# A change to a kernel

A Trainium2 kernel in raw Bass. Each change is traced through the code before it is run; then its result is given, and at the end why.

## The inputs

From the reference program:

~~~python
D_MODEL = 1024
BATCH = 1
SEQ = 2048
DEPTH = 1
DEC_BATCH = 1
DEC_SEQ = 512
PAST_LEN = 128
MIX_WIDTH = D_MODEL
RET_WIDTH = MIX_WIDTH // 2
RET_HEADS = 4
RET_DK = RET_WIDTH // RET_HEADS
RET_DV = RET_WIDTH // RET_HEADS
RET_CHUNK = 128
MLA_HEADS = 8
MLA_D_NOPE = 64
MLA_D_ROPE = 32
MLA_D_V = (MIX_WIDTH - RET_WIDTH) // MLA_HEADS
MLA_Q_LORA = D_MODEL // 4
MLA_KV_LORA = D_MODEL // 8
MLA_BLOCK_Q = 128
N_EXPERTS = 16
EXPERT_FF = D_MODEL
EC_CAPACITY_FACTOR = 2
ROPE_BASE = 10000.0
LN_EPS = 1e-5
RMS_EPS = 1e-6
DN_ALPHA = (2.0 * DEPTH) ** 0.25
DN_BETA = (8.0 * DEPTH) ** -0.25
IN_COLS = 4 * RET_WIDTH + MLA_Q_LORA + MLA_KV_LORA + MLA_D_ROPE
kernel_name = "hymba_retnet_mla_ec_moe_encoder"
_drawn_inputs = setup_inputs
def setup_inputs(seed: int = 0) -> dict:
    key = jax.random.key(seed)
    ks = jax.random.split(key, 24)
    f32 = jnp.float32
    nrm = lambda k, shape, scale: jax.random.normal(k, shape, f32) * scale
    decay_base = jnp.asarray(np.log(2.0 ** (5 + np.arange(RET_HEADS)) - 1.0), f32)
    return {
        "x_prompt": nrm(ks[0], (BATCH, SEQ, D_MODEL), 1.0),
        "x_sample": nrm(ks[1], (DEC_BATCH, DEC_SEQ, D_MODEL), 1.0),
        "w_in": nrm(ks[2], (DEPTH, D_MODEL, IN_COLS), D_MODEL ** -0.5),
        "ret_decay_fwd": decay_base[None] + nrm(ks[3], (DEPTH, RET_HEADS), 0.1),
        "ret_decay_bwd": decay_base[None] + nrm(ks[4], (DEPTH, RET_HEADS), 0.1),
        "ret_gn_w": 1.0 + nrm(ks[5], (DEPTH, RET_WIDTH), 0.01),
        "mla_q_norm_w": 1.0 + nrm(ks[6], (DEPTH, MLA_Q_LORA), 0.01),
        "mla_w_uq": nrm(ks[7], (DEPTH, MLA_Q_LORA, MLA_HEADS * (MLA_D_NOPE + MLA_D_ROPE)), MLA_Q_LORA ** -0.5),
        "mla_kv_norm_w": 1.0 + nrm(ks[8], (DEPTH, MLA_KV_LORA), 0.01),
        "mla_w_ukv": nrm(ks[9], (DEPTH, MLA_KV_LORA, MLA_HEADS * (MLA_D_NOPE + MLA_D_V)), MLA_KV_LORA ** -0.5),
        "mla_out_norm_w": 1.0 + nrm(ks[10], (DEPTH, MLA_HEADS * MLA_D_V), 0.01),
        "w_out": nrm(ks[11], (DEPTH, MIX_WIDTH, D_MODEL), MIX_WIDTH ** -0.5 * DN_BETA),
        "ln1_w": 1.0 + nrm(ks[12], (DEPTH, D_MODEL), 0.01),
        "ln1_b": nrm(ks[13], (DEPTH, D_MODEL), 0.01),
        "w_router": nrm(ks[14], (DEPTH, D_MODEL, N_EXPERTS), D_MODEL ** -0.5),
        "w_gate": nrm(ks[15], (DEPTH, N_EXPERTS, D_MODEL, EXPERT_FF), D_MODEL ** -0.5),
        "w_up": nrm(ks[16], (DEPTH, N_EXPERTS, D_MODEL, EXPERT_FF), D_MODEL ** -0.5),
        "w_down": nrm(ks[17], (DEPTH, N_EXPERTS, EXPERT_FF, D_MODEL), EXPERT_FF ** -0.5 * DN_BETA),
        "ln2_w": 1.0 + nrm(ks[18], (DEPTH, D_MODEL), 0.01),
        "ln2_b": nrm(ks[19], (DEPTH, D_MODEL), 0.01),
    }
def setup_inputs(seed=0):
    import zlib
    import numpy as np
    out = dict(_drawn_inputs(seed))
    spreads = {}
    factors = {'ret_gn_w': 8.0,
     'mla_q_norm_w': 8.0,
     'mla_kv_norm_w': 7.296,
     'mla_out_norm_w': 8.0,
     'ln1_w': 4.835,
     'ln1_b': 5.082,
     'ln2_w': 5.783,
     'ln2_b': 5.681}
    for name, (base, spread) in spreads.items():
        noise = np.random.default_rng([zlib.crc32(name.encode()), seed]).standard_normal(out[name].shape)
        drawn = base * np.exp(spread * noise) if base else spread * noise
        out[name] = __import__('jax').numpy.asarray(drawn.astype(out[name].dtype))
    for name, factor in factors.items():
        out[name] = (out[name] * factor).astype(out[name].dtype)
    return out
~~~

## The kernel

This version passes the check below. Parts that the changes do not touch are left out, as marked.

~~~python
from contextlib import ExitStack
import concourse.bass as bass
from concourse import mybir
F32 = mybir.dt.float32
F32R = mybir.dt.float32r
BF16 = mybir.dt.bfloat16
I32 = mybir.dt.int32
ALU = mybir.AluOpType
ACT = mybir.ActivationFunctionType
AX = mybir.AxisListType.X
P = 128
D = 1024
DK = D // P
SEQ_P, SEQ_S = 2048, 512
T = SEQ_P + SEQ_S
NT = T // P
NTP = SEQ_P // P
RH, RD = 4, 128
RW = RH * RD
QL, KVL, KR = 256, 128, 32
LAT = QL + KVL + KR
MH, MN, MV = 8, 64, 64
E, FF = 16, 1024
# ... lines 24 to 34 left out
def wait_from_one(eng, sem, n):
    if isinstance(n, int) and n <= 0:
        return
    eng.wait_ge(sem, n)
def wait_apart(eng, sem, n, passed):
    eng.wait_ge(sem, n).then_inc(passed, 1)
# ... lines 41 to 46 left out
class Core:
# ... lines 48 to 51 left out
    def sem(self, name):
        self.counted.append(self.nc.alloc_semaphore(name))
        return self.counted[-1]
# ... lines 55 to 58 left out
def setup_phase(c, ctx):
# ... lines 60 to 68 left out
    const_in, ln_steps, exps, tables = (c.sem(n) for n in ("const_in", "ln_steps", "exp_steps", "tables"))
    with ExitStack() as ph:
# ... lines 71 to 74 left out
        with nc.Block() as block:
            @block.sync
            def _(sp):
                sp.dma_start(c.const[:], d["consts"]).then_inc(const_in, 16)
                sp.dma_start(x[:, 0:RH], d["ret_decay_fwd"].partition_broadcast(P)).then_inc(const_in, 16)
                sp.dma_start(x[:, RH:2 * RH], d["ret_decay_bwd"].partition_broadcast(P)).then_inc(const_in, 16)
            @block.vector
            def _(v):
# ... lines 83 to 120 left out
            def _(a):
                a.wait_ge(ln_steps, 2)
                a.activation(e[:], tmp[:], ACT.Exp).then_inc(exps, 1)
                a.wait_ge(ln_steps, 2 + 5 + 20 + 3 + 2 * RH + 5)
                a.activation(arg[:], arg[:], ACT.Exp).then_inc(exps, 1)
                a.activation(arg2[:], arg2[:], ACT.Exp).then_inc(exps, 1)
def split_weights(c, ph, name, src, hi, lo, width, n_stage=2):
    stage = [ph.enter_context(c.nc.sbuf_tensor(f"{name}_stage{b}", [P, width], F32)) for b in range(n_stage)]
    loaded = [c.sem(f"{name}_loaded{b}") for b in range(n_stage)]
    hi_made, lo_made = c.sem(name + "_hi_made"), c.sem(name + "_lo_made")
# ... lines 131 to 135 left out
    def make_hi(a):
        for k in range(DK):
            a.wait_ge(loaded[k % n_stage], 16 * (k // n_stage + 1))
            a.activation(hi[:, k, :], stage[k % n_stage][:], ACT.Copy).then_inc(hi_made, 1)
# ... lines 140 to 145 left out
def retention_forward_phase(c):
    nc, d = c.nc, c.d
    W = 3 * RW
    with ExitStack() as ph:
# ... lines 150 to 161 left out
        kT = sb("kT", [P, RH, P])
# ... lines 163 to 166 left out
        x_in = [c.sem(f"a_x_in{b}") for b in range(2)]
        rec_out = [c.sem(f"a_rec_out{b}") for b in range(2)]
# ... lines 169 to 171 left out
        s = {n: c.sem("a_" + n) for n in names}
        ps = c.psum
# ... lines 174 to 190 left out
        with nc.Block() as block:
            @block.sync
            def _(sp):
                for b in range(2):
                    sp.dma_start(x[b][:], rows[b]).then_inc(x_in[b], 16)
                    sp.dma_start(rt[b][:].rearrange("p a n -> p (a n)"), rope_rows[b]).then_inc(x_in[b], 16)
                load_w(sp)
                def slot(t, b):
                    before, now, after = edge(t)
                    if not isinstance(t, int) or 0 < t < NT - 1:
                        sp.wait_ge(s["x_turned"], t)
                        sp.wait_ge(s["k_rotated"], t)
                        sp.dma_start(x[1 - b][:], rows[t + 1]).then_inc(x_in[1 - b], 16)
                        sp.dma_start(rt[1 - b][:].rearrange("p a n -> p (a n)"), rope_rows[t + 1]
                                     ).then_inc(x_in[1 - b], 16)
                    if before:
                        sp.wait_ge(s["o_made"], t)
                        sp.wait_ge(s["kvb_copied"], t)
                        sp.wait_ge(s["qT_copied"], t)
                        sp.dma_start(d["rec"][t - 1], rec[1 - b][:].rearrange("p a h e -> p (a h e)")
                                     ).then_inc(rec_out[1 - b], 16)
                per_tile(sp, slot)
                for b in range(2):
                    sp.wait_ge(rec_out[b], 16 * (NT // 2))
            @block.tensor
            def _(pe):
# ... lines 217 to 284 left out
            def _(a):
                w_make_hi(a)
                def take_x_hi(t, b):
                    a.wait_ge(s["x_turned"], t + 1)
                    a.activation(x_hi[b][:].rearrange("p k n -> p (k n)"),
                                 ps[:, 0:2, :].rearrange("p a n -> p (a n)"), ACT.Copy).then_inc(s["x_hi_made"], 1)
                def slot(t, b):
                    before, now, after = edge(t)
                    o = 1 - b
                    if before:
                        a.wait_ge(s["qk_turned"], t)
                        if not isinstance(t, int) or t >= 3:
                            a.wait_ge(rec_out[o], t * 8 - (16 if b == 0 else 8))
                        a.activation(rec[o][:, 0, :, :], ps[:, 5, :].rearrange("p (h e) -> p h e", h=RH), ACT.Copy
                                     ).then_inc(s["qT_copied"], 1)
                        a.activation(flat(kT[:]), ps[:, 6, :], ACT.Copy).then_inc(s["kT_copied"], 1)
                        a.wait_ge(s["kv_made"], t)
                        a.activation(flat(rec[o][:, 1, :, :]), ps[:, 6, :], ACT.Copy).then_inc(s["kvb_copied"], 1)
                    if after:
                        take_x_hi(t + 1, o)
                    if now:
                        a.wait_ge(s["v_projected"], t + 1)
                        a.activation(flat(v_[b][:]), ps[:, B_V, :], ACT.Copy).then_inc(s["v_copied"], 1)
                take_x_hi(0, 0)
                per_tile(a, slot)
            @block.vector
            def _(v):
# ... lines 312 to 372 left out
def retention_backward_phase(c, latents):
    nc, d = c.nc, c.d
    W0, W = 3 * RW, RW + LAT
    cq_hi, cq_lo, ckv_hi, ckv_lo, krT = latents
    PREP0 = 5
    LAST = NT + 5
    d["kn"] = nc.dram_tensor("kn", (2, MH * MN, T), F32, kind="Internal").ap()
    d["kr"] = nc.dram_tensor("kr", (2, KR, T), F32, kind="Internal").ap()
    d["qn"] = nc.dram_tensor("qn", (2, MH * MN, T), F32, kind="Internal").ap()
    d["qr"] = nc.dram_tensor("qr", (2, MH * KR, T), F32, kind="Internal").ap()
    d["v"] = nc.dram_tensor("v", (2, NT, P, MH * MV), F32, kind="Internal").ap()
    with ExitStack() as ph:
# ... lines 385 to 404 left out
        x_hi = [cq_hi[:, 1, b * D:(b + 1) * D].rearrange("p (k n) -> p k n", k=DK) for b in range(2)]
        x_lo = [cq_lo[:, 1, b * D:(b + 1) * D].rearrange("p (k n) -> p k n", k=DK) for b in range(2)]
        cq_ring = [[[t[:, 0, k * D + b * 512:k * D + (b + 1) * 512] for t in (cq_hi, cq_lo)] for b in range(2)]
                   for k in range(2)]
        ckv_ring = [[t[:, b * 512:(b + 1) * 512] for t in (ckv_hi, ckv_lo)] for b in range(2)]
# ... lines 410 to 415 stand in the diff
        NRAW = 14
        x_in = [c.sem(f"b_x_in{b}") for b in range(2)]
        rt_in = [c.sem(f"b_rt_in{b}") for b in range(4)]
        rec_in = [c.sem(f"b_rec_in{b}") for b in range(2)]
        ret_out = [c.sem(f"b_ret_out{b}") for b in range(2)]
# ... lines 421 to 427 stand in the diff
                 "state_zeroed w_hi_made w_lo_made filled rope_turned pair_hi_made pair_lo_made rope_summed").split()
        s = {n: c.sem("b_" + n) for n in names}
        ps = c.psum
# ... lines 431 to 442 left out
        pair_no = {key: n for n, key in enumerate([key for key in all_items if key[1] != "r"])}
        def uq_parts(k, dst):
# ... lines 445 to 447 left out
            for g in range(2):
                hh = h + g
                parts.append((src[:, g, :, 0:MN], dst[:, :, hh * MN:(hh + 1) * MN]))
                for a in range(2):
# ... lines 452 to 457 stand in the diff
                def load_x(u):
                    sp.dma_start(x[u % 2][:], rows[tile(u)]).then_inc(x_in[u % 2], 16)
# ... lines 460 to 464 left out
                def load_raw(k):
                    wait_from_one(sp, s["w_lo_made"], k - 2)
                    if k < DK:
                        dst, src = raw[k % 3], w_rows[k]
                    elif k < DK + 2:
                        dst, src = raw[k % 3][:, 0:512], d["w_ukv"][:, 512 * (k - DK):512 * (k - DK + 1)]
                    else:
                        h = 2 * (k - DK - 2)
                        dst = raw[k % 3][:, 0:512].rearrange("p (h n) -> p h n", h=2)
                        src = d["w_uq"][h:h + 2].rearrange("h p k n -> p h (k n)")
                    sp.dma_start(dst, src).then_inc(raw_in[k % 3], 16)
# ... lines 476 to 484 left out
                def store_pair(u, what):
# ... lines 486 to 488 left out
                    n = pair_no[u, what]
                    if what == "V":
                        dst = d["v"][:, 4 * tb + step].rearrange("a p n -> p a n")
                    elif what == "R":
                        dst = d["qr"][:, P * (step // 2):P * (step // 2 + 1), cols].rearrange("a p n -> p a n")
                    else:
                        dst = d["kn" if what == "K" else "qn"][:, P * step:P * (step + 1), cols].rearrange(
# ... lines 496 to 502 stand in the diff
                load_raw(1)
                load_raw(2)
# ... lines 505 to 508 left out
                for u in range(LAST):
# ... lines 510 to 539 left out
                    if u >= PREP0:
                        for what in ("V", "K", "Q"):
                            store_pair(u, what)
                store_pair(LAST - 1, "R")
# ... lines 544 to 551 stand in the diff
                    pe.wait_ge(x_in[u % 2], 16 * (u // 2 + 1))
                    wait_from_one(pe, s["x_hi_made"], u)
                    wait_from_one(pe, s["x_lo_made"], u)
# ... lines 555 to 565 left out
                def project_lat(u, half):
# ... lines 567 to 570 left out
                    if half == 1:
                        ins.then_inc(s["lat_projected"], 1)
                def prepare(u, what):
# ... lines 574 to 576 left out
                    if n >= 2:
# ... lines 578 to 580 left out
                        else:
                            pe.wait_ge(s["pair_lo_made"], pair_no[u2, what2] + 1)
# ... lines 583 to 644 left out
            def _(a):
                def split_hi(k):
                    a.wait_ge(raw_in[k % 3], 16 * (k // 3 + 1))
                    if k < DK:
                        a.activation(w_hi[:, k, :], raw[k % 3], ACT.Copy).then_inc(s["w_hi_made"], 1)
                    elif k < DK + 2:
                        h4 = k - DK
                        src = raw[k % 3][:, 0:512].rearrange("p (h a e) -> p a h e", h=4, a=2)
                        dst = ckv_hi[:, D:2 * D].rearrange("p (a h e) -> p a h e", a=2, h=MH)[:, :, 4 * h4:4 * h4 + 4, :]
                        for z in range(2):
                            ins = a.activation(dst[:, z], src[:, z], ACT.Copy)
                        ins.then_inc(s["w_hi_made"], 1)
                    else:
                        for src, dst in uq_parts(k, uq_hi):
                            ins = a.activation(dst, src, ACT.Copy)
                        ins.then_inc(s["w_hi_made"], 1)
                def take_x_hi(u):
                    a.wait_ge(s["x_turned"], u + 1)
                    a.activation(x_hi[u % 2].rearrange("p k n -> p (k n)"),
                                 ps[:, 0:2, :].rearrange("p a n -> p (a n)"), ACT.Copy).then_inc(s["x_hi_made"], 1)
# ... lines 665 to 673 stand in the diff
                        take_x_hi(0)
                for u in range(LAST):
                    now, before, after, prep = u < NT, 1 <= u <= NT, u + 1 < NT, u >= PREP0
                    b = u % 2
                    if prep:
                        take_hi(u, "V")
# ... lines 680 to 686 left out
                    if before:
# ... lines 688 to 694 left out
                        for k in range(3):
                            dst = (cq_ring[k][i % 2] if k < 2 else ckv_ring[i % 2])[0][:, cols]
# ... lines 697 to 706 left out
                    if now:
                        a.wait_ge(s["lat_projected"], u + 1)
# ... lines 709 to 716 left out
                        split_hi(DK + 2 * u)
                        split_hi(DK + 2 * u + 1)
# ... lines 719 to 727 stand in the diff
                    v.wait_ge(s["w_hi_made"], k + 1)
                    if k < DK:
                        v.tensor_tensor(w_lo[:, k, :], raw[k % 3], w_hi[:, k, :].bitcast(F32), ALU.subtract
                                        ).then_inc(s["w_lo_made"], 1)
                    elif k < DK + 2:
                        h4 = k - DK
                        src = raw[k % 3][:, 0:512].rearrange("p (h a e) -> p a h e", h=4, a=2)
                        his, los = (t[:, D:2 * D].rearrange("p (a h e) -> p a h e", a=2, h=MH)[:, :, 4 * h4:4 * h4 + 4, :]
# ... lines 736 to 739 left out
                    else:
                        for (src, hi), (_, lo) in zip(uq_parts(k, uq_hi), uq_parts(k, uq_lo)):
                            ins = v.tensor_tensor(lo, src, hi.bitcast(F32), ALU.subtract)
                        ins.then_inc(s["w_lo_made"], 1)
                def take_x_lo(u):
                    v.wait_ge(s["x_hi_made"], u + 1)
                    v.tensor_tensor(x_lo[u % 2].rearrange("p k n -> p (k n)"),
                                    ps[:, 0:2, :].rearrange("p a n -> p (a n)"),
                                    x_hi[u % 2].rearrange("p k n -> p (k n)").bitcast(F32), ALU.subtract
                                    ).then_inc(s["x_lo_made"], 1)
# ... lines 750 to 756 stand in the diff
                ins.then_inc(s["state_zeroed"], 1)
                for k in range(DK):
# ... lines 759 to 761 left out
                for u in range(LAST):
# ... lines 763 to 791 left out
                    if before:
# ... lines 793 to 802 left out
                        v.tensor_tensor(kr[1 - b][:, 1, :], ps[0:KR, 5, 3 * P:4 * P], kr[1 - b][:, 0, :].bitcast(F32),
                                        ALU.subtract).then_inc(s["kr_lo_made"], 1)
# ... lines 805 to 845 left out
                    if prep:
                        i, step = preps(u)
                        n = (u - PREP0) // 2
                        what = kinds(step)[3]
                        v.wait_ge(s["filled"], item_no[u, what] + 1)
                        if step == 0:
                            v.wait_ge(cos_sin_in[i % 2], 128 * (i // 2 + 1))
                        if step % 2 == 0:
                            if n >= 1:
                                v.wait_ge(s["pair_hi_made"], pair_no[u - 1, "R"] + 1)
                                v.wait_ge(s["pair_lo_made"], pair_no[u - 1, "R"] + 1)
                            v.tensor_tensor(turned1, ps[:, 6 + item_no[u, what] % 2, :], cos_sin[i % 2][:, 0, :],
                                            ALU.mult).then_inc(s["rope_turned"], 1)
                        else:
                            wait_from_one(v, s["rope_summed"], n)
                            v.tensor_tensor(turned2[:], ps[:, 6 + item_no[u, what] % 2, :], cos_sin[i % 2][:, 1, :],
                                            ALU.mult).then_inc(s["rope_turned"], 1)
                            v.wait_ge(s["rope_turned"], u - PREP0 + 1)
# ... lines 864 to 870 stand in the diff
UNITS = 4 * 8 + 2
BLOCK_OF = [j // 8 for j in range(SLOTS)]
PREP_MISC = 2 * NB + 3 + 1
def key_tile(j):
    return 2 * (j % 8) if j < 32 else NTP + 2 * (j - 32)
def head_plan():
    units = [[] for _ in range(SLOTS)]
    misc = [[] for _ in range(SLOTS)]
# ... lines 879 to 902 left out
def attention_phase(c, latents):
    nc, d = c.nc, c.d
    ps = c.psum
    KQ = MN + KR
# ... lines 907 to 910 left out
    with ExitStack() as ph:
        sb = lambda n, s, dt=F32: ph.enter_context(nc.sbuf_tensor(n, s, dt))
        qT = [(sb(f"qT_hi{b}", [P, T], F32R), sb(f"qT_lo{b}", [P, T], F32R)) for b in range(2)]
        kT = [(latents[0][:, b, :], latents[1][:, b, :]) for b in range(2)]
        vals = [(sb(f"v_hi{b}", [P, NT, MV + 1], F32R), sb(f"v_lo{b}", [P, NT, MV + 1], F32R)) for b in range(2)]
# ... lines 916 to 920 left out
        mx, den = sb("mx", [P, 8]), sb("den", [P, 4])
        mx4 = [sb(f"mx4_{b}", [P, 4]) for b in range(2)]
        hi_in = [c.sem(f"m_hi_in{b}") for b in range(2)]
        lo_in = [c.sem(f"m_lo_in{b}") for b in range(2)]
        v_in = [c.sem(f"m_v_in{b}") for b in range(2)]
        o_out = [c.sem(f"m_o_out{b}") for b in range(2)]
        names = ("constant_rows scored hi_made raw_made lo_made mixed unit_scored unit_reduced mx4_made row_turned row_made "
                 "oT_made out_turned den_made o_made").split()
        s = {n: c.sem("m_" + n) for n in names}
        NBH = NB * MH
        def block_no(g):
            return (g // SLOTS) * NB + BLOCK_OF[g % SLOTS]
# ... lines 933 to 939 left out
                bank7.append(("out", out_slot[g]))
        def wait_bank7(eng, what, n):
            k = bank7.index((what, n))
# ... lines 943 to 948 stand in the diff
                def load(h):
                    b = h % 2
                    for w, arrived in ((0, hi_in), (1, lo_in)):
                        rows = slice(MN * h, MN * (h + 1))
                        sp.dma_start(kT[b][w][0:MN, :].bitcast(F32), d["kn"][w, rows, :]).then_inc(arrived[b], 16)
                        sp.dma_start(qT[b][w][0:MN, :].bitcast(F32), d["qn"][w, rows, :]).then_inc(arrived[b], 16)
                        sp.dma_start(qT[b][w][MN:KQ, :].bitcast(F32), d["qr"][w, KR * h:KR * (h + 1), :]).then_inc(arrived[b], 16)
                        if h < 2:
                            sp.dma_start(kT[b][w][MN:KQ, :].bitcast(F32), d["kr"][w]).then_inc(arrived[b], 16)
                    for w in range(2):
                        sp.dma_start(vals[b][w][:, :, 0:MV].bitcast(F32), d["v"][w, :, :, MV * h:MV * (h + 1)].rearrange("t p e -> p t e")
                                     ).then_inc(v_in[b], 16)
                load(0)
                load(1)
                for n, (g0, h, qb) in enumerate(starts):
                    if qb == 0 and 1 <= h < MH - 1:
                        sp.wait_ge(s["scored"], h * SLOTS)
                        sp.wait_ge(s["mixed"], h * SLOTS)
                        load(h + 1)
                    sp.wait_ge(s["o_made"], n + 1)
                    sp.dma_start(d["o"][4 * qb:4 * qb + 4, :, h, :].rearrange("t p e -> p t e"), o[n % 2][:]
                                 ).then_inc(o_out[n % 2], 16)
                for b in range(2):
                    sp.wait_ge(o_out[b], 16 * NBH // 2)
            def arrivals(h):
                return 64 + (h // 2) * 48
            @block.tensor
            def _(pe):
                def unit(n):
                    h, j = n // SLOTS, n % SLOTS
# ... lines 979 to 991 stand in the diff
                    h, j = g // SLOTS, g % SLOTS
                    b, qb = h % 2, BLOCK_OF[j]
                    if j % 8 == 0:
                        pe.wait_ge(s["row_made"], block_no(g) + 1)
# ... lines 996 to 1002 stand in the diff
                        rows = slice((key_tile(j) + z) * P, (key_tile(j) + z + 1) * P)
                        ins = mm3(pe, ps[:, 2 * (g % 2) + z, :], (kT[b][0][0:KQ + 1, rows], kT[b][1][0:KQ + 1, rows]),
                                  (qT[b][0][0:KQ + 1, q_cols], qT[b][1][0:KQ + 1, q_cols]), True, True)
                    ins.then_inc(s["scored"], 1)
                def mix(g):
# ... lines 1008 to 1012 left out
                    if first:
                        wait_from_one(pe, s["oT_made"], block_no(g))
# ... lines 1015 to 1046 left out
            def _(a):
# ... lines 1048 to 1059 left out
                def take_out(n):
# ... lines 1061 to 1063 left out
                    a.activation(oT[:], ps[0:MV + 1, 4, :], ACT.Copy).then_inc(s["oT_made"], 1)
                for g in range(-AHEAD, TOTAL + 1):
                    if g in out_slot:
                        take_out(out_slot[g])
                    if 0 <= g + LATE < TOTAL:
# ... lines 1069 to 1088 stand in the diff
                        wait_from_one(v, s["row_turned"], m - 1)
                        if qb < 4:
                            pairs = mx[:].rearrange("p (q z) -> p q z", z=2)
                            v.tensor_tensor(mx4[m % 2][:], pairs[:, :, 0], pairs[:, :, 1], ALU.max
                                            ).then_inc(s["mx4_made"], 1)
                        else:
                            v.tensor_copy(mx4[m % 2][:], mx[:, 0:4]).then_inc(s["mx4_made"], 1)
                def make_lo(g):
                    v.wait_ge(s["raw_made"], g + 1)
                    wait_from_one(v, s["mixed"], g - 3)
                    v.tensor_tensor(p_lo[g % 4][:], p_raw[g % 2][:], p_hi[g % 4][:].bitcast(F32), ALU.subtract
                                    ).then_inc(s["lo_made"], 1)
                def take_out(n):
                    v.wait_ge(s["out_turned"], n + 1)
                    src = ps[:, 7, 0:4 * (MV + 1)].rearrange("p (q e) -> p q e", e=MV + 1)
                    wait_from_one(v, s["o_made"], n)
                    v.reciprocal(den[:], src[:, :, MV]).then_inc(s["den_made"], 1)
                    v.wait_ge(s["den_made"], n + 1)
                    if n >= 2:
# ... lines 1108 to 1119 stand in the diff
                    if 0 <= g + LATE < TOTAL:
                        make_lo(g + LATE)
                    if g in out_slot:
                        take_out(out_slot[g])
def output_phase(c, aff):
    nc, d, ps = c.nc, c.d, c.psum
    with ExitStack() as ph:
        sb = lambda n, s, dt=F32: ph.enter_context(nc.sbuf_tensor(n, s, dt))
        w_hi, w_lo = sb("wo_hi", [P, DK, D], F32R), sb("wo_lo", [P, DK, D], F32R)
# ... lines 1129 to 1145 left out
        cat_in = [c.sem(f"o_cat_in{b}") for b in range(2)]
        x_in = [c.sem(f"o_x_in{b}") for b in range(2)]
        stored = [c.sem(f"o_stored{b}") for b in range(2)]
# ... lines 1149 to 1151 left out
        s = {n: c.sem("o_" + n) for n in names}
# ... lines 1153 to 1165 left out
        with nc.Block() as block:
            @block.sync
            def _(sp):
                def load_cat(u, b):
                    sp.dma_start(cat[b][:, 0:RW], d["ret"][u]).then_inc(cat_in[b], 16)
                    sp.dma_start(cat[b][:, RW:D], d["o"][u].rearrange("p h e -> p (h e)")).then_inc(cat_in[b], 16)
# ... lines 1172 to 1197 left out
            def _(pe):
# ... lines 1199 to 1239 left out
            def _(a):
                w_make_hi(a)
                def scale(u, b, arrived):
                    a.wait_ge(cat_in[b], arrived)
                    a.activation(junk[:], cat[b][:, RW:D], ACT.Square, accum_out=sq[:]).then_inc(s["squared"], 1)
# ... lines 1245 to 1247 left out
                    a.activation(cat[b][:, RW:D], cat[b][:, RW:D], ACT.Copy, scale=mrstd[:]).then_inc(s["scaled"], 1)
                def make_hi(u, b):
                    a.wait_ge(s["weighted"], u + 1)
                    a.activation(cat_hi[b][:], weighted[:], ACT.Copy).then_inc(s["hi_made"], 1)
                def slot(u, b):
# ... lines 1253 to 1265 left out
                    if there(u, -1):
# ... lines 1267 to 1269 left out
                        a.activation(x1a[1 - b][:], x1[1 - b][:], ACT.Copy, scale=ALPHA).then_inc(s["alpha_made"], 1)
# ... lines 1271 to 1276 left out
            def _(g):
                def add_bias(u, b):
                    g.wait_ge(s["ln_weighted"], u + 1)
                    if not isinstance(u, int) or u >= 2:
                        g.wait_ge(stored[b], u * 16 - (0 if b == 0 else 16))
                    g.tensor_tensor(x1[b][:], r[:], ln_b[:], ALU.add).then_inc(s["x1_made"], 1)
                g.wait_ge(s["const_in"], 64)
                add_bias(0, 0)
                add_bias(1, 1)
                with g.Fori(1, NT // 2) as i:
                    add_bias(i * 2, 0)
                    add_bias(i * 2 + 1, 1)
            @block.vector
            def _(v):
# ... lines 1291 to 1304 left out
                def slot(u, b):
                    if there(u, -1):
# ... lines 1307 to 1315 left out
                        v.bn_stats(bstat[:, 1, :], r[:, 512:D]).then_inc(s["stats"], 1)
# ... lines 1317 to 1341 left out
                v.tensor_reduce(top[:], affv, AX, ALU.max).then_inc(s["top_made"], 1)
                v.wait_ge(s["top_made"], 1)
                v.tensor_tensor(affv, affv, bc(top[:], 2, [P, NT, E]), ALU.subtract).then_inc(s["shifted"], 1)
                v.wait_ge(s["exped"], 1)
                v.tensor_reduce(total[:], affv, AX, ALU.add).then_inc(s["total_made"], 1)
# ... lines 1347 to 1350 left out
def routing_phase(c, aff, slot_no, vals):
    nc, d, ps = c.nc, c.d, c.psum
    G = 2 * E
    with ExitStack() as ph:
# ... lines 1355 to 1360 left out
        totals, before = sb("totals", [P, 2, NT, E]), sb("before", [P, 2, NT, E])
        rank = sb("rank", [P, 2, NT, E])
        t1, t2 = sb("rt1", [P, NT, E]), sb("rt2", [P, NT, E])
        searched, counted, compared = c.sem("r_searched"), c.sem("r_counted"), c.sem("r_compared")
        placed, prefixed, masks_made = c.sem("r_placed"), c.sem("r_prefixed"), c.sem("r_masks_made")
# ... lines 1366 to 1368 left out
        at = lambda tile, g, dt=None: (tile[:] if dt is None else tile[:].bitcast(dt))[:, g * E:(g + 1) * E]
        affv = aff[:].rearrange("p (t e) -> p t e", e=E)
        TRI = c.const[:, C_TRI:C_TRI + P]
        with nc.Block() as block:
            @block.tensor
            def _(pe):
                with pe.Fori(0, BITS) as i:
                    pe.wait_ge(compared, i + 1)
                    pe.matmul(ps[:, 0, 0:G], ones[:], counts[:], start=True, stop=True).then_inc(counted, 1)
                pe.wait_ge(masks_made, 1)
                for m in range(2):
                    row = mask[:, m, :, :].rearrange("p t e -> p (t e)")
                    pe.matmul(ps[:, 1 + m, 0:NT * E], TRI, row, start=True, stop=True)
                    pe.matmul(ps[:, 3 + m, 0:NT * E], ones[:], row, start=True, stop=True).then_inc(prefixed, 1)
            @block.vector
            def _(v):
                n = [0]
                def step(ins, sem=placed):
                    n[0] += 1
                    ins.then_inc(sem, 1)
                    v.wait_ge(sem, n[0])
# ... lines 1390 to 1455 left out
def moe_phase(c, slot_no, vals):
    nc, d, ps = c.nc, c.d, c.psum
# ... lines 1458 to 1463 left out
    with ExitStack() as ph:
# ... lines 1465 to 1478 left out
        gate_next, gate, part = sb("gate_next", [P, 3]), sb("gate", [P, 3]), sb("gate_part", [P, 3])
        raw_in = [c.sem(f"e_raw_in{r}") for r in range(4)]
# ... lines 1481 to 1483 left out
        s = {n: c.sem("e_" + n) for n in names}
# ... lines 1485 to 1497 left out
        with nc.Block() as block:
            @block.sync
            def _(sp):
                for n in range(4):
                    sp.dma_start(shaped(raw[n], n), chunk_source(0, n)).then_inc(raw_in[n], 16)
                with sp.Fori(0, E - 1) as e:
                    for n in range(4, CHUNKS + 4):
                        wait_apart(sp, s["lo_made"], e * CHUNKS + (n - 3), s["sp_passed"])
                        src = chunk_source(e, n) if n < CHUNKS else chunk_source(e + 1, n - CHUNKS)
                        m = n if n < CHUNKS else n - CHUNKS
                        sp.dma_start(shaped(raw[n % 4], m), src).then_inc(raw_in[n % 4], 16)
                for n in range(4, CHUNKS):
                    sp.wait_ge(s["lo_made"], (E - 1) * CHUNKS + (n - 3))
                    sp.dma_start(shaped(raw[n % 4], n), chunk_source(E - 1, n)).then_inc(raw_in[n % 4], 16)
            @block.gpsimd
            def _(g):
                def gather(e):
                    g.wait_ge(s["next_made"], e + 1)
                    if not isinstance(e, int) or e > 0:
                        wait_apart(g, s["turned"], e * DK, s["g_passed"])
                    for st, n in ST:
                        g.indirect_dma_start(out=xe[0:n, st, :], out_offset=None, in_=d["x1"],
                                             in_offset=bass.IndirectOffsetOnAxis(ap=idx_next[0:n, st:st + 1], axis=0)
                                             ).then_inc(s["gathered"], 16)
                def body(e, more):
                    if more:
                        gather(e + 1)
                    g.wait_ge(s["scattered"], e * 48)
                    for st, n in ST:
                        wait_apart(g, s["y_taken"], e * 6 + (4 + st), s["g_passed"])
                        g.indirect_dma_start(out=d["acc"], out_offset=bass.IndirectOffsetOnAxis(
                            ap=idx[0:n, st:st + 1], axis=0), in_=y[0:n, st, :], in_offset=None, compute_op=ALU.add
                        ).then_inc(s["scattered"], 16)
                gather(0)
                experts(g, body)
                g.wait_ge(s["scattered"], E * 48)
            @block.tensor
            def _(pe):
# ... lines 1536 to 1605 left out
            def _(a):
                def make_hi(e, step):
                    for n in (2 * step, 2 * step + 1):
                        a.wait_ge(raw_in[n % 4], e * 48 + 16 * (n // 4 + 1))
                        a.activation(w_hi[n % 4][:], raw[n % 4][:], ACT.Copy).then_inc(s["hi_made"], 1)
# ... lines 1611 to 1614 left out
                def take_y(e, half, st, n):
                    a.wait_ge(s["y_scored"], e * 6 + (3 * half + st + 1))
                    bank = (4 if half == 0 else 0) + st
# ... lines 1618 to 1629 left out
                def used(eng, e, step):
                    if step < 4:
                        eng.wait_ge(s["up_scored"], e * NF + (2 * step + 2))
                    else:
                        eng.wait_ge(s["y_scored"], e * 6 + 3 * (step - 3))
# ... lines 1635 to 1659 left out
            def _(v):
# ... lines 1661 to 1698 left out
                def take_turned(e, k):
                    v.wait_ge(s["xT_hi_made"], e * DK + (k + 1))
                    v.tensor_tensor(xT[1][:, k, :], ps[:, 7 if k % 2 == 0 else 3, 0:SL],
                                    xT[0][:, k, :].bitcast(F32), ALU.subtract).then_inc(s["xT_lo_made"], 1)
# ... lines 1703 to 1737 left out
def final_norm_phase(c):
    nc, d = c.nc, c.d
    R = 4
    with ExitStack() as ph:
# ... lines 1742 to 1762 left out
        with nc.Block() as block:
            @block.sync
            def _(sp):
                sp.dma_start(ln_w[:], d["ln2_w"].partition_broadcast(P)).then_inc(s["const_in"], 16)
                sp.dma_start(ln_b[:], d["ln2_b"].partition_broadcast(P)).then_inc(s["const_in"], 16)
                for r in range(R):
                    sp.dma_start(x[r][:], rows[r]).then_inc(x_in[r], 16)
                with sp.Fori(1, NT // R) as i:
                    for r in range(R):
                        sp.wait_ge(s["normed"], i * R + (r - R + 1))
                        sp.dma_start(x[r][:], rows[i * R + r]).then_inc(x_in[r], 16)
            @block.scalar
            def _(a):
                def take_root(i, r, t):
                    a.wait_ge(s["var_made"], t + 1)
                    a.activation(root[r][:], var[r][:], ACT.Sqrt).then_inc(s["rooted"], 1)
                def normalise(i, r, t):
                    a.wait_ge(out[r], i * 16)
                    a.wait_ge(s["shift_made"], t + 1)
                    a.activation(z[r][:], x[r][:], ACT.Identity, scale=rstd[r][:], bias=shift[r][:]
                                 ).then_inc(s["normed"], 1)
                tiles(a, take_root, normalise)
            @block.vector
            def _(v):
                v.wait_ge(s["const_in"], 32)
                def stats(i, r, t):
                    v.wait_ge(x_in[r], i * 16 + 16)
                    v.bn_stats(bstat[r][:, 0, :], x[r][:, 0:512])
                    v.bn_stats(bstat[r][:, 1, :], x[r][:, 512:D]).then_inc(s["stats"], 1)
                    wait_apart(v, s["stats"], t + 1, s["v_passed"])
                    v.bn_aggr(mv[r][:], bstat[r][:].rearrange("p a n -> p (a n)")).then_inc(s["aggregated"], 1)
                    v.wait_ge(s["aggregated"], t + 1)
                    v.tensor_scalar(var[r][:], mv[r][:, 1:2], LN_EPS, None, ALU.add).then_inc(s["var_made"], 1)
                def scale_and_shift(i, r, t):
                    v.wait_ge(s["rooted"], t + 1)
                    v.reciprocal(rstd[r][:], root[r][:]).then_inc(s["rstd_made"], 1)
                    v.wait_ge(s["rstd_made"], t + 1)
                    v.scalar_tensor_tensor(out=shift[r][:], in0=mv[r][:, 0:1], scalar=-1.0, in1=rstd[r][:],
                                           op0=ALU.mult, op1=ALU.mult).then_inc(s["shift_made"], 1)
                def weigh(i, r, t):
                    v.wait_ge(s["normed"], t + 1)
                    v.tensor_tensor(z[r][:], z[r][:], ln_w[:], ALU.mult).then_inc(s["weighted"], 1)
                tiles(v, stats, scale_and_shift, weigh)
            @block.gpsimd
            def _(g):
                g.wait_ge(s["const_in"], 32)
                def tile(i, r, t):
                    g.wait_ge(s["weighted"], t + 1)
                    g.wait_ge(out[r], i * 16)
                    g.tensor_tensor(o[r][:], z[r][:], ln_b[:], ALU.add).then_inc(s["o_made"], 1)
                    g.wait_ge(s["o_made"], t + 1)
                    g.dma_start(out_rows[t], o[r][:]).then_inc(out[r], 16)
                tiles(g, tile)
                for r in range(R):
                    g.wait_ge(out[r], 16 * (NT // R))
def build(nc, shapes, phases=99):
# ... lines 1819 to 1828 left out
    with ExitStack() as ctx:
# ... lines 1830 to 1843 left out
        if phases >= 4:
            aff, slot_no = (ctx.enter_context(nc.sbuf_tensor(n, [P, NT * E], F32)) for n in ("aff", "slot_no"))
            vals = ctx.enter_context(nc.sbuf_tensor("vals", [P, NT, E, 5], BF16))
# ... lines 1847 to 1910 left out
~~~

## The check

Each version is built for the chip and then run in the instruction-level simulator with its race detector on. The run must end, and the outputs must be finite and agree with the reference within bounds. A version can fail by a data race, a semaphore race, a deadlock, NaN or inf, wrong values, a read of memory that it has not written, or a refusal by the build. The simulator fills memory that was never written with NaN and refuses most reads of bytes that still belong to an earlier tile. The race detector takes semaphore waits and drains, with what follows from them, as order. Queue order serves between TensorE's matmuls and transposes, except in the row-tile case below; on another engine it does not order a compute instruction's write after an earlier compute instruction's read, whatever the distance. It also counts as data races, when nothing orders them, two engines on one PSUM bank and 32-partition quadrant, reads included; two matmuls from different row tiles of one tiling mode into one bank and quadrant; and two Pool instructions in which different Q7 cores both read or both write the same 16 partitions, the cores being counted from each operand's start partition. A wait on an engine's compute instruction covers its earlier compute instructions. Most reads of SBUF or PSUM bytes last written under another tensor's name are refused, padding included.

## Change 1, to the kernel above

~~~diff
--- before.py
+++ after.py
@@ -410,6 +410,7 @@
         wk = [t[:, D:D + 512] for t in (ckv_hi, ckv_lo)]
         wv = [t[:, D + 512:2 * D] for t in (ckv_hi, ckv_lo)]
         pair = [cq_hi[:, :, 2 * D:T], cq_lo[:, :, 2 * D:T], pair2[:]]
+        pair += [t[:, 1, b * D:(b + 1) * D].rearrange("p (a n) -> p a n", a=2) for t in (cq_hi, cq_lo) for b in range(2)]
         cos_sin = [krT[:, b * D:(b + 1) * D].rearrange("p (a n) -> p a n", a=2) for b in range(2)]
         turned1 = krT[:, 2 * D:T]
         raw = [krT[:, 0:W], krT[:, W:2 * W], raw_last[:]]
@@ -421,7 +422,7 @@
         raw_in = [c.sem(f"b_raw_in{b}") for b in range(3)]
         kr_out = [c.sem(f"b_kr_out{b}") for b in range(2)]
         cos_sin_in = [c.sem(f"b_cos_sin_in{b}") for b in range(2)]
-        pair_out = [c.sem(f"b_pair_out{b}") for b in range(3)]
+        pair_out = [c.sem(f"b_pair_out{b}") for b in range(7)]
         names = ("lw_in x_turned x_hi_made x_lo_made gate_projected lat_projected crossed gated squared rooted "
                  "cross_weighted o_made stats aggregated var_made rstd_made normed ret_made state_decayed state_made "
                  "lat_normed kr_turning kr_rotated lat_turned lat_hi_made lat_lo_made kr_hi_made kr_lo_made "
@@ -452,6 +453,16 @@
                     at = 512 + 256 * a + KR * hh
                     parts.append((src[:, g, :, MN + KR * a:MN + KR * (a + 1)], dst[:, :, at:at + KR]))
             return parts
+        home, uses, used = {}, {}, [0] * 7
+        for (u, what), n in pair_no.items():
+            late = n - pair_no.get((NT + 1, "V"))
+            home[n] = n % 3 if late < 0 else (late + 3) % 7
+            uses[n] = used[home[n]]
+            used[home[n]] += 1
+        def wait_home(eng, n):
+            if home[n] > 2:
+                eng.wait_ge(s["lat_projected"], NT)
+            wait_from_one(eng, pair_out[home[n]], 16 * uses[n])
         with nc.Block() as block:
             @block.sync
             def _(sp):
@@ -496,7 +507,7 @@
                             "a p n -> p a n")
                     sp.wait_ge(s["pair_hi_made"], n + 1)
                     sp.wait_ge(s["pair_lo_made"], n + 1)
-                    sp.dma_start(dst, pair[n % 3].bitcast(F32)).then_inc(pair_out[n % 3], 16)
+                    sp.dma_start(dst, pair[home[n]].bitcast(F32)).then_inc(pair_out[home[n]], 16)
                 load_x(0)
                 load_rec(0)
                 load_raw(0)
@@ -544,8 +555,8 @@
                 for b in range(2):
                     sp.wait_ge(ret_out[b], 16 * (NT // 2))
                     sp.wait_ge(kr_out[b], 16 * (NT // 2))
-                for b in range(3):
-                    sp.wait_ge(pair_out[b], 16 * len(range(b, len(pair_no), 3)))
+                for b in range(7):
+                    sp.wait_ge(pair_out[b], 16 * used[b])
             @block.tensor
             def _(pe):
                 def turn(u):
@@ -665,9 +676,8 @@
                 def take_hi(u, what):
                     n, m = item_no[u, what], pair_no[u, what]
                     a.wait_ge(s["filled"], n + 1)
-                    if m >= 3:
-                        a.wait_ge(pair_out[m % 3], 16 * (m // 3))
-                    a.activation(pair[m % 3][:, 0, :], ps[:, 6 + n % 2, :], ACT.Copy).then_inc(s["pair_hi_made"], 1)
+                    wait_home(a, m)
+                    a.activation(pair[home[m]][:, 0, :], ps[:, 6 + n % 2, :], ACT.Copy).then_inc(s["pair_hi_made"], 1)
                 for k in range(DK):
                     split_hi(k)
                     if k == 1:
@@ -719,9 +729,8 @@
                     if prep and preps(u)[1] % 2:
                         m = pair_no[u, "R"]
                         a.wait_ge(s["rope_summed"], (u - PREP0) // 2 + 1)
-                        if m >= 3:
-                            a.wait_ge(pair_out[m % 3], 16 * (m // 3))
-                        a.activation(pair[m % 3][:, 0, :], turned1, ACT.Copy).then_inc(s["pair_hi_made"], 1)
+                        wait_home(a, m)
+                        a.activation(pair[home[m]][:, 0, :], turned1, ACT.Copy).then_inc(s["pair_hi_made"], 1)
             @block.vector
             def _(v):
                 def split_lo(k):
@@ -750,7 +759,7 @@
                 def take_lo(u, what):
                     n, m = item_no[u, what], pair_no[u, what]
                     v.wait_ge(s["pair_hi_made"], m + 1)
-                    v.tensor_tensor(pair[m % 3][:, 1, :], ps[:, 6 + n % 2, :], pair[m % 3][:, 0, :].bitcast(F32),
+                    v.tensor_tensor(pair[home[m]][:, 1, :], ps[:, 6 + n % 2, :], pair[home[m]][:, 0, :].bitcast(F32),
                                     ALU.subtract).then_inc(s["pair_lo_made"], 1)
                 for b in range(2):
                     ins = v.memset(state[b][:], 0.0)
@@ -864,7 +873,7 @@
                             v.tensor_tensor(turned1, turned1, turned2[:], ALU.add).then_inc(s["rope_summed"], 1)
                             m = pair_no[u, what]
                             v.wait_ge(s["pair_hi_made"], m + 1)
-                            v.tensor_tensor(pair[m % 3][:, 1, :], turned1, pair[m % 3][:, 0, :].bitcast(F32), ALU.subtract
+                            v.tensor_tensor(pair[home[m]][:, 1, :], turned1, pair[home[m]][:, 0, :].bitcast(F32), ALU.subtract
                                             ).then_inc(s["pair_lo_made"], 1)
 NB = T // 512
 SLOTS = 4 * 8 + 2
@@ -943,6 +952,8 @@
             if k > 0:
                 before, m = bank7[k - 1]
                 eng.wait_ge(s["row_made" if before == "row" else "o_made"], m + 1)
+        def unit_bank(n):
+            return (5, 0, 2)[n % 3] if n < 8 else 5
         with nc.Block() as block:
             @block.sync
             def _(sp):
@@ -979,13 +990,13 @@
                     b, qb, r = h % 2, BLOCK_OF[j], j % 8
                     if j == 0:
                         pe.wait_ge(hi_in[b], arrivals(h))
-                    wait_from_one(pe, s["unit_reduced"], n)
+                    wait_from_one(pe, s["unit_reduced"], n if n >= 8 else n - 2)
                     for z in range(2):
                         if qb < 4:
                             qt, kb = 4 * qb + r // 2, 2 * (r % 2) + z
                         else:
                             qt, kb = NTP + 2 * r + z, 4
-                        ins = pe.matmul(ps[:, 5 + z, :], qT[b][0][0:KQ, qt * P:(qt + 1) * P],
+                        ins = pe.matmul(ps[:, unit_bank(n) + z, :], qT[b][0][0:KQ, qt * P:(qt + 1) * P],
                                         kT[b][0][0:KQ, kb * 512:(kb + 1) * 512], start=True, stop=True)
                     ins.then_inc(s["unit_scored"], 1)
                 def score(g):
@@ -996,7 +1007,9 @@
                     if j == 0:
                         pe.wait_ge(lo_in[b], arrivals(h))
                         if h < 2:
-                            pe.wait_ge(s["constant_rows"], h + 1)
+                            pe.wait_ge(s["constant_rows"], 5 * (h + 1))
+                        if h == 0:
+                            pe.wait_ge(s["unit_reduced"], 8)
                     wait_from_one(pe, s["raw_made"], g - 1)
                     q_cols = slice(512 * qb, 512 * (qb + 1))
                     for z in range(2):
@@ -1069,20 +1082,30 @@
                         exponentials(g + LATE)
                     if g in row_slot:
                         take_row(row_slot[g])
+            @block.gpsimd
+            def _(g):
+                n = 0
+                for b in range(2):
+                    for part, value in ((kT[b][0][KQ:KQ + 1, :], 1.0), (kT[b][1][KQ:KQ + 1, :], 0.0),
+                                        (qT[b][1][KQ:KQ + 1, :], 0.0), (vals[b][0][:, :, MV:MV + 1], 1.0),
+                                        (vals[b][1][:, :, MV:MV + 1], 0.0)):
+                        wait_from_one(g, s["constant_rows"], n)
+                        g.memset(part.bitcast(F32), value).then_inc(s["constant_rows"], 1)
+                        n += 1
             @block.vector
             def _(v):
                 def reduce(n):
                     h, j = n // SLOTS, n % SLOTS
                     qb, r = BLOCK_OF[j], j % 8
-                    m = block_no(n)
+                    m, bank = block_no(n), unit_bank(n)
                     v.wait_ge(s["unit_scored"], n + 1)
                     if r == 0:
                         wait_from_one(v, s["mx4_made"], m)
                     if qb < 4:
-                        v.tensor_reduce(mx[:, r:r + 1], ps[:, 5:7, :].rearrange("p a n -> p (a n)"), AX, ALU.max
+                        v.tensor_reduce(mx[:, r:r + 1], ps[:, bank:bank + 2, :].rearrange("p a n -> p (a n)"), AX, ALU.max
                                         ).then_inc(s["unit_reduced"], 1)
                     else:
-                        v.tensor_reduce(mx[:, 2 * r:2 * r + 2], ps[:, 5:7, :], AX, ALU.max
+                        v.tensor_reduce(mx[:, 2 * r:2 * r + 2], ps[:, bank:bank + 2, :], AX, ALU.max
                                         ).then_inc(s["unit_reduced"], 1)
                     if r == (7 if qb < 4 else 1):
                         v.wait_ge(s["unit_reduced"], n + 1)
@@ -1108,12 +1131,6 @@
                         v.wait_ge(o_out[n % 2], 16 * (n // 2))
                     v.tensor_tensor(o[n % 2][:], src[:, :, 0:MV], bc(den[:], 2, [P, 4, MV]), ALU.mult
                                     ).then_inc(s["o_made"], 1)
-                for b in range(2):
-                    v.memset(kT[b][0][KQ:KQ + 1, :].bitcast(F32), 1.0)
-                    v.memset(kT[b][1][KQ:KQ + 1, :].bitcast(F32), 0.0)
-                    v.memset(qT[b][1][KQ:KQ + 1, :].bitcast(F32), 0.0)
-                    v.memset(vals[b][0][:, :, MV:MV + 1].bitcast(F32), 1.0)
-                    v.memset(vals[b][1][:, :, MV:MV + 1].bitcast(F32), 0.0).then_inc(s["constant_rows"], 1)
                 for g in range(-AHEAD, TOTAL + 1):
                     if g + AHEAD < TOTAL:
                         reduce(g + AHEAD)
~~~

### Trace

1. Hunks in order.
- `pair +=` adds four [P, 2, 512] views over row 1, columns 0 to 2D, of `cq_hi` and `cq_lo`.
- `pair_out` grows from 3 to 7 semaphores.
- `home`, `uses`, `used` and `wait_home` are new: a buffer index per item and its wait.
- `store_pair`, the final sync waits, `take_hi`, the "R" copies and `take_lo` switch from `m % 3` to `home[m]`.
- `unit_bank` sends units 0 to 7 to PSUM banks 5, 0, 2 in turn. The wait in `unit` and the reads in `reduce` follow it.
- `score` waits `constant_rows` at 5 per head, and `unit_reduced` 8 at head 0.
- The five memsets per buffer move from Vector to Pool, chained on `constant_rows`.

2. Which bytes are the new homes? `x_hi[b]` is `cq_hi[:, 1, b*D:(b+1)*D]` and `x_lo[b]` is the same of `cq_lo`. So `pair[3]`, `pair[4]` are x_hi 0 and 1, and `pair[5]`, `pair[6]` are x_lo 0 and 1. Their columns stop at 2D, while `pair[0]` and `pair[1]` start at 2D. `cq_ring` lies in row 0, columns up to 2D. The ckv tensors and `krT` are other tensors. Among the printed users only the x buffers overlap; lines 385 to 404 are left out.

3. The home table. Prep runs for u = 5 to 24 (`LAST` = 25), so `(NT + 1, "V")` is u = 21, block 4, step 0. "V" is stored in every prep slot, so the key exists and `get` returns a number, N0. For late = 0, 1, 2, 3 the homes are 3, 4, 5, 6; for late = 4, 5, 6 they are 0, 1, 2; late = 7 gives 3 again. Below N0 the rule is n % 3 as before. `uses[n]` counts earlier items with the same home, because `pair_no` is walked in numbering order.

4. Is any x buffer still in use when home 3 is first written? x_hi is last written by `take_x_hi(19)`, issued in slot 18 because `after` needs u + 1 < 20. x_lo(19) is made by Vector after `x_hi_made`. The tensor engine reads both in `project_lat`, and `lat_projected` reaches 20 only with half 1 of tile 19. Scalar writes home 3 in slot 21 after `eng.wait_ge(s["lat_projected"], NT)` and after `filled` for the slot-21 "V" item, a later tensor instruction. Any gate matmul of tile 19, wherever it sits, is covered by that wait too. Vector's `take_x_lo(19)` read of x_hi is ordered through the x_lo that the projection must consume; its exact wait is in left-out lines. No printed access stays open.

5. Vector's lo writes carry no `wait_home`. `take_lo` waits `pair_hi_made` m + 1, which Scalar raises after its own `wait_home` for m. The same wait stands in front of the "R" subtraction. Both conditions reach Vector through that increment.

6. Reuse of a home. For late = 4 (home 0) the wait is 16 times all earlier uses of home 0, the last of them n % 3 = 0 just below N0. For late = 7 (home 3) the wait is 16, the store of late 0. Each store on a given `pair_out[h]` is issued only after the hi and lo of that item, which followed the complete earlier count. Thus two stores on one semaphore are never in flight together, and partial increments cannot mix. The Trainium skill's DMA page says only the full 16 means all data landed; every threshold is a multiple of 16 over ordered stores.

7. Could the looser ring deadlock? Reuse distances are 5 to 7 items across the transition and 7 afterwards, against 3 before. Every wait is therefore for a store at least as old as in the old ring. The `lat_projected` wait at slot 21 depends on slot-19 tensor work, which does not depend on any late home. The end waits `16 * used[b]` for 7 semaphores, and `used` is final because the loop runs at build. Four more semaphores are allocated; the total cannot be formed from the printed lines.

8. Types and shapes. `pair[home][:, 0, :]` is [P, 512], as before. The store source [P, 2, 512] matches `"a p n -> p a n"` for all three destinations. The element type is that of `cq_hi`, where Scalar already writes `x_hi` with the same Copy and Vector writes `x_lo` with the same subtraction.

9. Attention units. The banks are: n = 0: 5, 6; 1: 0, 1; 2: 2, 3; 3: 5, 6; 4: 0, 1; 5: 2, 3; 6: 5, 6; 7: 0, 1; from 8 on: 5, 6. Unit 3 waits `unit_reduced` 1, so unit 0 has been read. Unit 7 waits 5, so unit 4 has been read. Unit 8 waits 8. Units 0, 1, 2 wait for no `unit_reduced` count and touch three disjoint pairs. While Vector reads one pair, the tensor engine writes another, so bank collisions do not arise. Bank 4 (mix) and bank 7 (rows, outputs) are not named.

10. Scores against units in banks 0 to 3. `score(g)` writes banks 2*(g % 2) and the next. g = 0 waits `row_made` 1, which needs block 0's eight maxima, and now also `unit_reduced` 8. Units 1, 2, 4, 5, 7, the only ones in banks 0 to 3, are all reduced by then. g = 1 follows on the same queue. Can the wait of 8 hang? Units 0 to 7 had to be issued before `score(0)` already, since `row_made` depends on them, and `reduce` needs only `unit_scored` and, at r = 0, `mx4_made` 0. Nothing of `score` is in that chain. Closed.

11. `reduce` computes `bank` from the same function, so its reads match the writes. In the qb = 4 branch n is at least 32, hence bank 5 as before. Each Vector instruction has at most one PSUM input, and `mx` handling keeps its `mx4_made` and `unit_reduced` waits.

12. Pool memsets. All targets are SBUF, so the rule that GpSimd cannot touch PSUM is not in play; start partition is 96 (KQ = 64 + 32) or 0. Each waits for `constant_rows` n, making the ten sequential, so the different-core write rule does not bite. Counts after the two rounds are 5 and 10. `score` at head 0 waits 5 and at head 1 waits 10, exactly `5 * (h + 1)`.

13. Who reads those bytes earlier? `unit` reads only rows 0:KQ. `score` reads row KQ after its wait. `mix` reads the MV column of `vals` on the tensor queue; its g belongs to a head whose first score has been issued and waited. Loads write rows below KQ and columns 0:MV, so no byte overlaps. Row KQ of qT hi is not in the Pool list and is not touched by it.

14. Pool had no body in this Block before. Its first memsets hit `latents` rows whose last use is in the previous phase. Stores from those are waited by sync at that phase's end, and the phases' Blocks are the boundary; the removed Vector memsets leaned on the same boundary, and other printed phases start Pool, for example `gather(0)`, inside a fresh Block. How the Block synchronises is not printed, so a little doubt remains.

15. Weighing. The riskiest new access is Scalar's write of homes 3 to 6 over the x buffers; `eng.wait_ge(s["lat_projected"], NT)` closes it. Next is the use of banks 0 to 3 by early units, closed by `pe.wait_ge(s["unit_reduced"], 8)`. No fault was found in the printed lines; residual risk lies in the left-out lines of the backward phase and the semaphore total. The forecast is that the version will pass.

Verdict before the run: it passes the check (chance of passing: 88 in 100).

### Result

The version passed the check. It also gave the right result on a Trainium2 chip.

## Why change 1 passed

A near version failed with a data race:

~~~text
RaceCondition: Serialization hazard (Pool instruction with Q7 core 0 writing SBUF partitions 96-111 then Pool instruction with Q7 core 6 writing SBUF partitions 96-111): the earlier instruction is Pool instruction #7 and engine Pool is only synchronized with Pool instructions through #4 when the current instruction issues; two Q7 cores both reading, or both writing, the same 16 SBUF partitions at the same time can corrupt data and hang the Pool engine (seen on trn2 hardware). Make the Pool engine wait for the earlier instruction's completion before it issues the current one.
Earlier instruction:
[cut]
~~~

From that version to this one:

~~~diff
--- before.py
+++ after.py
@@ -1008,5 +1008,5 @@
                         pe.wait_ge(lo_in[b], arrivals(h))
                         if h < 2:
-                            pe.wait_ge(s["constant_rows"], h + 1)
+                            pe.wait_ge(s["constant_rows"], 5 * (h + 1))
                         if h == 0:
                             pe.wait_ge(s["unit_reduced"], 8)
@@ -1085,10 +1085,12 @@
             @block.gpsimd
             def _(g):
+                n = 0
                 for b in range(2):
-                    g.memset(kT[b][0][KQ:KQ + 1, :].bitcast(F32), 1.0)
-                    g.memset(kT[b][1][KQ:KQ + 1, :].bitcast(F32), 0.0)
-                    g.memset(qT[b][1][KQ:KQ + 1, :].bitcast(F32), 0.0)
-                    g.memset(vals[b][0][:, :, MV:MV + 1].bitcast(F32), 1.0)
-                    g.memset(vals[b][1][:, :, MV:MV + 1].bitcast(F32), 0.0).then_inc(s["constant_rows"], 1)
+                    for part, value in ((kT[b][0][KQ:KQ + 1, :], 1.0), (kT[b][1][KQ:KQ + 1, :], 0.0),
+                                        (qT[b][1][KQ:KQ + 1, :], 0.0), (vals[b][0][:, :, MV:MV + 1], 1.0),
+                                        (vals[b][1][:, :, MV:MV + 1], 0.0)):
+                        wait_from_one(g, s["constant_rows"], n)
+                        g.memset(part.bitcast(F32), value).then_inc(s["constant_rows"], 1)
+                        n += 1
             @block.vector
             def _(v):
~~~

The riskiest place is the Pool body. Two operand shapes alternate there: rows `[KQ:KQ + 1, :]` of `kT` and `qT`, starting at partition 96 (64 + 32), and the `vals` columns, starting at 0 over 128 partitions.

The deciding rule comes from the check's text and the message: Q7 cores are counted from the operand's start, and two cores may not both write the same 16 partitions unordered. So core 0 serves partitions 96-111 for the row memsets, while core 6 serves them for `vals`.

The GPSIMD page adds that consecutive Pool instructions are no barrier between cores.

In the near version nothing stood between the memsets, and only the last of each five raised `constant_rows`. The message's core 0 then core 6 on 96-111 is likely a row memset, probably `qT[b][1]`, followed by `vals[b][0]`; it does not name the tensors.

Here `wait_from_one(g, s["constant_rows"], n)` stands before every memset and each one increments. The wait is skipped at n = 0 and then runs from 1 to 9, so each memset completes before the next issues. The tensor engine's threshold had to become `5 * (h + 1)`, that is 5 and 10. In the kernel before the change Vector made these memsets, so no Q7 cores were involved.

The trace in hindsight. The forecast was right. Step 12 decided it: start partitions 96 and 0, ten memsets in sequence, thresholds 5 and 10. It did not spell out which cores collide.

Step 7 is false at "Reuse distances are 5 to 7 items across the transition". The last three old items sit in homes 0 to 2 in an order set by N0, so distances of 5 to 9 are possible. If numbering follows the slots, N0 = 16 × 3 + 8 = 56, giving 6, 6 and 9. Its conclusion, no tighter than the old ring, survives.

Step 4's "Any gate matmul of tile 19, wherever it sits, is covered" rested on left-out order. The pass settles that doubt, the Block boundary of step 14 and the semaphore total of step 7 for this version.

To carry over. When memsets move from Vector to Pool, list each operand's start partition, count the Q7 cores from it, and require a completion wait or an explicit drain between Pool writes in which different cores cover the same 16 partitions. If every memset then increments the semaphore, recount the consumer's threshold.
